# A change to a kernel

A Trainium2 kernel in raw Bass for eight cores. Each change is traced through the code before it is run; then its result is given, and at the end why.

## The inputs

From the reference program:

~~~python
D_MODEL = 1024
BATCH = 8
SEQ = 2048
DEPTH = 1
GRID_W = 64
NA_HEADS = 8
NA_HEAD_DIM = 64
NA_WIN_ROWS = 8
NA_WIN_COLS = 16
DIFF_HEADS = 4
DIFF_QK_DIM = 64
DIFF_V_DIM = 2 * DIFF_QK_DIM
Q_BLOCK = 128
MEM_TOKENS = 256
MEM_HEADS = 4
MEM_HEAD_DIM = 128
D_FF = 2816
N_BRANCH = 3
NORM_EPS = 1e-6
NA_WIDTH = NA_HEADS * NA_HEAD_DIM
DIFF_QK_WIDTH = DIFF_HEADS * 2 * DIFF_QK_DIM
DIFF_V_WIDTH = DIFF_HEADS * DIFF_V_DIM
MEM_WIDTH = MEM_HEADS * MEM_HEAD_DIM
IN_WIDTH = 3 * NA_WIDTH + 2 * DIFF_QK_WIDTH + DIFF_V_WIDTH + MEM_WIDTH
def setup_inputs(seed: int = 0) -> dict:
    key = jax.random.key(seed)
    ks = jax.random.split(key, 32)
    f32 = jnp.float32
    nrm = lambda k, shape, scale: jax.random.normal(k, shape, f32) * scale
    gain = lambda k, shape: 1.0 + 0.05 * jax.random.normal(k, shape, f32)
    L, D = DEPTH, D_MODEL
    return {
        "x": jax.random.normal(ks[0], (BATCH, SEQ, D), f32),
        "mem": jax.random.normal(ks[1], (BATCH, MEM_TOKENS, D), f32),
        "ffn1_norm": gain(ks[2], (L, D)),
        "ffn1_w_gate": nrm(ks[3], (L, D, D_FF), D ** -0.5),
        "ffn1_w_up": nrm(ks[4], (L, D, D_FF), D ** -0.5),
        "ffn1_w_down": nrm(ks[5], (L, D_FF, D), D_FF ** -0.5),
        "mix_norm": gain(ks[6], (L, D)),
        "w_in": nrm(ks[7], (L, D, IN_WIDTH), D ** -0.5),
        "na_rpb": nrm(ks[8], (L, NA_HEADS, 2 * NA_WIN_ROWS - 1, 2 * NA_WIN_COLS - 1), 0.1),
        "diff_lambda_q1": nrm(ks[9], (L, DIFF_QK_DIM), 0.1),
        "diff_lambda_k1": nrm(ks[10], (L, DIFF_QK_DIM), 0.1),
        "diff_lambda_q2": nrm(ks[11], (L, DIFF_QK_DIM), 0.1),
        "diff_lambda_k2": nrm(ks[12], (L, DIFF_QK_DIM), 0.1),
        "diff_subln": gain(ks[13], (L, DIFF_V_DIM)),
        "mem_norm": gain(ks[14], (L, D)),
        "w_mem_kv": nrm(ks[15], (L, D, 2 * MEM_WIDTH), D ** -0.5),
        "w_gate": nrm(ks[16], (L, D, N_BRANCH * D), D ** -0.5),
        "b_gate": nrm(ks[17], (L, N_BRANCH * D), 0.01),
        "w_br_na": nrm(ks[18], (L, NA_WIDTH, D), NA_WIDTH ** -0.5),
        "w_br_diff": nrm(ks[19], (L, DIFF_V_WIDTH, D), DIFF_V_WIDTH ** -0.5),
        "w_br_mem": nrm(ks[20], (L, MEM_WIDTH, D), MEM_WIDTH ** -0.5),
        "w_out": nrm(ks[21], (L, D, D), D ** -0.5),
        "ffn2_norm": gain(ks[22], (L, D)),
        "ffn2_w_gate": nrm(ks[23], (L, D, D_FF), D ** -0.5),
        "ffn2_w_up": nrm(ks[24], (L, D, D_FF), D ** -0.5),
        "ffn2_w_down": nrm(ks[25], (L, D_FF, D), D_FF ** -0.5),
        "final_norm": gain(ks[26], (D,)),
    }
~~~

## The kernel

This version passes the check below. Parts that the changes do not touch are left out, as marked.

~~~python
import contextlib
import numpy as np
import concourse.bass as bass
import concourse.mybir as mybir
from concourse.bass_utils import run_bass_kernel_spmd
F32 = mybir.dt.float32
BF16 = mybir.dt.bfloat16
AF = mybir.ActivationFunctionType
ALU = mybir.AluOpType
S = 2048
D = 1024
NT = 16
KD = 8
# ... lines 14 to 16 left out
LAM_INIT = 0.2
SLOPES = [2.0 ** (-8.0 * (i + 1) / 4) for i in range(4)]
# ... lines 19 to 22 left out
SEMS = (
    ["xa0", "xa1", "xa2", "xa3", "x1", "x2", "x3", "par", "mwq", "ident", "mem", "wkv0", "wkv1", "nab", "wout", "gfin",
     "wsl0", "wsl1", "wm0", "wm1", "out0", "out1", "out2", "out3", "eps", "setup"]
    + [f"n{s}_{k}" for s in (1, 2, 3, 4) for k in ("ss", "ln", "rstd", "hb", "tr", "hT", "ob")]
# ... lines 27 to 37 stand in the diff
        return [(kt, 5 + 4 * t + kt) for kt in range(4)]
    if t >= 14:
        return [(kt, 13 + 4 * (t - 14) + (kt - 12)) for kt in range(12, 16)]
    return [(kt, kt - t + 2) for kt in range(t - 2, t + 3)]
# ... lines 42 to 47 left out
def build_nab(rpb):
    out = np.empty((8, 21, 128, 128), np.float32)
    idx = np.arange(128)
    for v, (t, kt) in enumerate(na_variant_reps()):
        qr = 2 * t + idx // 64
# ... lines 53 to 76 left out
def build_nc():
    nc = bass.Bass("TRN2", target_bir_lowering=False)
    def din(name, shape):
        return nc.dram_tensor(name, list(shape), F32, kind="ExternalInput").ap()
# ... lines 81 to 86 left out
    wgate_d = din("w_gate", [D, 3072])
    wbr_d = [din("w_br_mem", [512, D]), din("w_br_na", [512, D]), din("w_br_diff", [512, D])]
    wout_d = din("w_out", [D, D])
    NPAR = 441
# ... lines 91 to 94 left out
    qaug_d = din("qaug", [2, 4, 512])
    corr_d = din("corr", [128, 4, 128])
# ... lines 97 to 99 left out
    hT = nc.alloc_sbuf_tensor("hT", [128, KD, S], BF16)
    par = nc.alloc_sbuf_tensor("par", [128, NPAR], F32)
    identb = nc.alloc_sbuf_tensor("identb", [128, 128], BF16)
    stat = nc.alloc_sbuf_tensor("stat", [128, 64], F32)
    epsb = nc.alloc_sbuf_tensor("epsb", [128, 1], F32)
    RB = 110592
    R = nc.alloc_sbuf_tensor("R", [128, RB // 4], F32)
    def rv(off, nbytes, dt, pat=None, **kw):
        assert off % 4 == 0 and nbytes % 4 == 0 and off + nbytes <= RB
        v = R[:, off // 4:(off + nbytes) // 4]
        if dt is not F32:
            v = v.bitcast(dt)
        if pat:
            v = v.rearrange(pat, **kw)
        return v
    banks = [nc.alloc_psum_tensor("B%d" % i, [128, 512], F32) for i in range(3)]
    pairs = [nc.alloc_psum_tensor("P%d" % i, [128, 1024], F32) for i in range(2)]
    last_bank = nc.alloc_psum_tensor("B7", [128, 512], F32)
    def bk(i):
        if 3 <= i <= 6:
            return pairs[(i - 3) // 2][:, 512 * ((i - 3) % 2):512 * ((i - 3) % 2) + 512]
        return last_bank[:, :] if i == 7 else banks[i][:, :]
    def bkb(i):
        return bk(i).bitcast(BF16)
    def kpn(w2d):
        return w2d.rearrange("(k p) n -> p k n", p=128)
# ... lines 126 to 129 left out
    sublnc = stat[:, 37:38]
# ... lines 131 to 145 left out
    oT = rv(32768, 16384, BF16, "p (k n) -> p k n", k=4)
    junk_m = rv(86144, 2048, BF16)
    SB = 55296
    qT = rv(SB, 4096, BF16)
    nq = [rv(49152 + i * 8192, 4096, BF16) for i in range(2)]
    nk = [rv(53248 + i * 8192, 4096, BF16) for i in range(2)]
    notok = [rv(65536 + i * 256, 256, BF16) for i in range(8)]
    nw = [rv(67712 + i * 2048, 2048, BF16, "p (k n) -> p k n", k=KD) for i in range(3)]
    nE = [[rv(73856 + i * 2560 + hh * 1280, 1280, BF16) for hh in range(2)] for i in range(2)]
    nv = [rv(80000 + i * 4224, 4160, BF16, "p (t h c) -> p t h c", t=NT, h=2) for i in range(2)]
    nb = [rv(88448 + i * 10752, 10752, BF16) for i in range(2)]
    nbt = [b.rearrange("p (h v q) -> p h v q", h=2, v=21) for b in nb]
    wsl = [[rv(SB + 12416 + s * 6144 + i * 2048, 2048, BF16, "p (k n) -> p k n", k=KD) for i in range(3)]
# ... lines 159 to 168 left out
    wkvs = [rv(off, 8192, BF16, "p (k n) -> p k n", k=KD) for off in (40960, 32768)]
    wmq = [rv(24576 + h * 2048, 2048, BF16, "p (k n) -> p k n", k=KD) for h in range(4)]
    mv = rv(65536, 2112, BF16, "p (t h c) -> p t h c", t=2, h=4)
    mq = [rv(49152 + h * 4096, 4096, BF16) for h in range(4)]
# ... lines 173 to 191 stand in the diff
    with contextlib.ExitStack() as es:
        sm = {n: es.enter_context(nc.semaphore(n)) for n in SEMS}
        block = es.enter_context(nc.Block())
# ... lines 195 to 199 left out
        def inverse_root(e, s, t0, nt, nth):
            e.activation(out=tmps[t0 // 4][:, t0 % 4:t0 % 4 + nt], in_=ss[:, t0:t0 + nt], func=AF.Ln, scale=1.0 / D,
                         bias=epsb[:, 0:1])._wait_ge(sm[f"n{s}_ss"], t0 + nt).then_inc(sm[f"n{s}_ln"], 1)
# ... lines 203 to 248 left out
        def dve_norm_tile(e, s, t, gcol):
            e.tensor_tensor(
# ... lines 251 to 253 left out
                op=ALU.mult)._wait_ge(sm[f"n{s}_tr"], t + 1).then_inc(sm[f"n{s}_hT"], 1)
# ... lines 255 to 263 left out
        def pool_ffn_pair(e, s, wg_d, wu_d, pi):
            sl = pi % 3
            if pi >= 3:
                e.wait_ge(sm[f"f{s}_up"], pair_done(pi - 3))
            e.dma_start(out=wgs[s][sl], in_=kpn(wg_d[:, pi * 256:(pi + 1) * 256])).then_inc(sm[f"f{s}_w{sl}"], 16)
            e.dma_start(out=wus[s][sl], in_=kpn(wu_d[:, pi * 256:(pi + 1) * 256])).then_inc(sm[f"f{s}_w{sl}"], 16)
        def pool_ffn_down(e, s, wd_d, gi):
# ... lines 271 to 274 left out
            elif s == 2:
                e.wait_ge(sm["wo_p"], 32)
# ... lines 277 to 284 left out
        def pe_ffn(e, s):
            for gi, grp in enumerate(GROUPS):
                ncg, c0, u0 = 2 * len(grp), 2 * grp[0], units_before(gi)
                for i, (cl, n) in enumerate(ffn_units(gi)):
                    u = u0 + i
                    pi, cc = grp[cl // 2], cl % 2
                    sl = pi % 3
                    pg, pu = bk(u % 2), bk(2 + u % 2)
                    if n == 0 and cc == 0:
                        e.wait_ge(sm[f"f{s}_w{sl}"], 32 * (pi // 3 + 1))
                    if u == 0 and s == 2:
                        e.wait_ge(sm["wo_x"], 32)
# ... lines 297 to 379 left out
        def act_mem_norm(e, i):
# ... lines 381 to 387 left out
            if i == 2:
                e.activation(out=tmps[0][:, 0:2], in_=ssm, func=AF.Ln, scale=1.0 / D,
                             bias=epsb[:, 0:1])._wait_ge(sm["m_ss"], 2).then_inc(sm["m_ln"], 1)
# ... lines 391 to 425 left out
        def pool_memkv(e):
# ... lines 427 to 433 left out
            e.dma_start(out=wkvs[1], in_=kpn(wkv_d[:, 512:1024])).then_inc(sm["wkv1"], 16)
# ... lines 435 to 462 left out
        def pe_mem(e):
            def project(i):
                h, n = i // 4, i % 4
                for k in range(KD):
                    ins = e.matmul(bk(2 if i in (1, 3) else 7), lhsT=wmq[h][:, k, :], rhs=hT[:, k, n * 512:(n + 1) * 512],
                                   start=(k == 0), stop=(k == KD - 1))
                    if k == 0 and i >= 2:
                        ins._wait_ge(sm["m_q"], i - 1 if i < 4 else i)
                ins.then_inc(sm["m_qp"], 1)
# ... lines 472 to 492 left out
            def turned(i):
                if i:
                    e.wait_ge(sm["m_oT"], i)
                for j in range(4):
                    ins = e.transpose(out=bkb(2)[:, j * 128:(j + 1) * 128], in_=mo[i % 2][:, j, :],
                                      identity=identb[:])
                    if j == 0:
                        ins._wait_ge(sm["m_on"], 2 * i + 2)
                ins.then_inc(sm["m_ot"], 1)
# ... lines 502 to 530 left out
        def dve_mem(e):
            def turned(i):
                e.tensor_copy(out=oT[:, i // 4, (i % 4) * 512:(i % 4 + 1) * 512], in_=bkb(2)[:, 0:512]
                              )._wait_ge(sm["m_ot"], i + 1).then_inc(sm["m_oT"], 1)
            for i in range(16):
# ... lines 536 to 549 left out
                if i:
                    turned(i - 1)
            turned(15)
        def pool_merge(e, b, c):
            sl = c % 2
# ... lines 555 to 569 stand in the diff
                ins.then_inc(sm["g_gp"], 1)
# ... lines 571 to 577 stand in the diff
                ins.then_inc(sm["g_yp"], 1)
            gate(0)
            for i in range(32):
                if i + 1 < 32:
                    gate(i + 1)
                if i == 0:
                    branch_ready()
                output(i)
        def act_merge(e, b):
            for i in range(32):
# ... lines 588 to 590 left out
                e.activation(out=sigs[b][i % 2], in_=bk(3 + i % 3), func=AF.Sigmoid, bias=par[:, bcol:bcol + 1]
                             )._wait_ge(sm["g_gp"], 32 * b + i + 1).then_inc(sm["g_sig"], 1)
        def dve_merge(e, b):
            for i in range(32):
                c, n = i // 4, i % 4
                mslice = mergedT[:, c, n * 512:(n + 1) * 512]
                e.wait_ge(sm["g_yp"], 32 * b + i + 1)
                e.tensor_tensor(out=tts[b][i % 2] if b else mslice, in0=bk(i % 3), in1=sigs[b][i % 2], op=ALU.mult
                                )._wait_ge(sm["g_sig"], 32 * b + i + 1).then_inc(sm["g_y"], 1)
# ... lines 600 to 623 stand in the diff
                e.wait_ge(sm["a_mul"], 32 * (hp - 1))
# ... lines 625 to 669 stand in the diff
                kt0, _, w = window(i)
# ... lines 671 to 677 stand in the diff
                        ins = e.matmul(bk(i % 2)[:, hh * 65:(hh + 1) * 65], lhsT=nE[i % 2][hh][:, c * 128:(c + 1) * 128],
                                       rhs=nv[hp % 2][:, kt0 + c, hh, :], start=(hh == 0 and c == 0), stop=(c == w - 1),
                                       skip_group_check=True)
# ... lines 681 to 708 stand in the diff
                w = window(i)[2]
                for hh in range(2):
                    if hh == 0:
# ... lines 712 to 740 stand in the diff
                if i % 16 == 0 and hh == 0:
                    e.wait_ge(sm["a_bias"], 8 * (hp + 1))
                E = nE[i % 2][hh][:, 0:128 * w]
                e.tensor_tensor(out=E, in0=E, in1=nbt[hp % 2][:, hh, v0:v0 + w, :].rearrange("p v q -> p (v q)"), op=ALU.mult
                                )._wait_ge(sm["a_exp"], 2 * i + hh + 1).then_inc(sm["a_mul"], 1)
            def normed(i):
                o2 = bk(i % 2)[:, 0:130].rearrange("p (h c) -> p h c", h=2)
                rc = stat[:, 44 + 2 * (i % 2):46 + 2 * (i % 2)]
                if i >= 2:
# ... lines 750 to 774 stand in the diff
                    JOB[kind, blk] = nj
                    nj += 1
        JOB["T", 16] = nj
        def load_df_w(e, h):
            li = 8 + h
            if h >= 2:
                e.wait_ge(sm["d_job"], JOB["q", 4 * h - 6] + 1)
            for i, c0 in enumerate((O_DQ, O_DK, O_DV)):
                e.dma_start(out=wsl[li % 2][i], in_=kpn(win_d[:, c0 + h * 128:c0 + (h + 1) * 128])
                            ).then_inc(sm[f"wsl{li % 2}"], 16)
        def load_df_aug(e, h):
            if h >= 2:
# ... lines 787 to 803 stand in the diff
        def pe_df(e):
            def q_mm(bank, blk, k):
                return e.matmul(bank, lhsT=wsl[(blk // 4) % 2][0][:, k, :],
                                rhs=hT[:, k, (blk % 4) * 512:(blk % 4 + 1) * 512], start=(k == 0), stop=(k == KD - 1))
            def k_mm(bank, h, n, k):
                return e.matmul(bank, lhsT=wsl[h % 2][1][:, k, :], rhs=hT[:, k, n * 512:(n + 1) * 512],
                                start=(k == 0), stop=(k == KD - 1))
            def v_mm(bank, h, g, tt, k):
# ... lines 812 to 836 stand in the diff
                if kt == 0:
                    e.wait_ge(sm["d_qr"], blk + 1)
                    if n == 0:
                        e.wait_ge(sm[f"d_aug{h % 2}"], 32 * (h // 2 + 1))
# ... lines 841 to 847 stand in the diff
                    ql, qr = dq[blk % 2][m]
                    if kt // 4 != n:
                        ins = e.matmul(ps, lhsT=kk, rhs=ql if kt // 4 < n else qr, start=True, stop=True)
                    else:
                        c = 128 * jj
                        if jj:
                            e.matmul(ps[:, 0:c], lhsT=kk, rhs=qr[:, 0:c], start=True, stop=True)
                        e.matmul(ps[:, c:512], lhsT=kk, rhs=ql[:, c:512], start=True, stop=False)
                        ins = e.matmul(ps[:, c:c + 128], lhsT=identb[:], rhs=corr[:, h, :], start=False, stop=True)
                ins.then_inc(sm["d_s"], 1)
            def values(U):
# ... lines 859 to 865 stand in the diff
                for a in range(8):
                    j, m = a // 2, a % 2
                    ins = e.matmul(banks[a // 3][:, (a % 3) * 129:(a % 3) * 129 + 129],
                                   lhsT=dE[U % 3][:, m * 512 + j * 128:m * 512 + j * 128 + 128],
                                   rhs=dv[h % 2][:, kt, 0:129], start=(kt == 0 and a % 3 == 0), stop=(kt == NT - 1),
# ... lines 871 to 875 left out
            def job_q(blk, ks):
                for k in ks:
                    ins = q_mm(bk(7), blk + 1, k)
                    if k == 0:
                        ins._wait_ge(sm["d_free"], JOB["q", blk])
                    if k == KD - 1:
                        ins.then_inc(sm["d_job"], 1)
            def job_k(blk, ks):
                for k in ks:
                    ins = k_mm(bk(7), blk // 4 + 1, blk % 4, k)
                    if k == 0:
                        ins._wait_ge(sm["d_free"], JOB["k", blk])
                    if k == KD - 1:
                        ins.then_inc(sm["d_job"], 1)
            def job_v(blk, halves):
                for i in halves:
                    for k in range(4 * (i % 2), 4 * (i % 2) + 4):
                        ins = v_mm(bk(7), blk // 4 + 1, blk % 4, i // 2, k)
                        if i == 0 and k == 0:
                            ins._wait_ge(sm["d_free"], JOB["v", blk])
                if 7 in halves:
                    ins.then_inc(sm["d_job"], 1)
            def job_t(blk):
                e.wait_ge(sm["d_wn"], blk)
                e.wait_ge(sm["d_free"], JOB["T", blk])
                for j in range(4):
                    ins = e.transpose(out=bkb(7)[:, j * 128:(j + 1) * 128], in_=wn[:, j * 128:(j + 1) * 128],
                                      identity=identb[:])
                ins.then_inc(sm["d_job"], 1)
            def jobs(U):
# ... lines 906 to 908 left out
                if blk < 12 and 5 <= kt <= 8:
                    if kt == 5 and blk % 4 == 0:
                        e.wait_ge(sm[f"wsl{(blk // 4 + 1) % 2}"], 48 * ((blk // 4 + 1) // 2 + 1))
                    job_v(blk, [2 * (kt - 5), 2 * (kt - 5) + 1])
                if blk < 12 and 10 <= kt <= 13:
# ... lines 914 to 920 stand in the diff
                e.wait_ge(sm["d_exp"], U + 1)
                if U + 2 < 256:
                    scores(U + 2)
                values(U)
                jobs(U)
            job_t(16)
        def act_df(e):
# ... lines 928 to 932 left out
            for U in range(256):
                blk, kt = U // 16, U % 16
                e.activation(out=dE[U % 3], in_=pairs[U % 2][:, :], func=AF.Exp,
                             bias=-SLOPES[blk // 4] * 512.0 * abs(kt // 4 - blk % 4)
                             )._wait_ge(sm["d_s"], U + 1).then_inc(sm["d_exp"], 1)
# ... lines 938 to 951 stand in the diff
                e.tensor_copy(out=dk[h % 2][0][0:64, c], in_=bank[0:64, :])._wait_ge(sm["d_job"], job + 1)
                e.tensor_copy(out=dk[h % 2][1][64:128, c], in_=bank[64:128, :]).then_inc(sm["d_free"], 1)
            def free_v(bank, h, g, job):
                e.tensor_copy(out=dv[h % 2][:, 4 * g:4 * g + 4, 0:128], in_=bank.rearrange("p (t c) -> p t c", t=4)
                              )._wait_ge(sm["d_job"], job + 1).then_inc(sm["d_free"], 1)
            def free_q(bank, blk, job):
                for m in range(2):
                    r = slice(64 * m, 64 * m + 64)
                    ins = e.tensor_scalar(out=dq[blk % 2][m][0][r, :], in0=bank[r, :], scalar1=0.125, scalar2=None,
                                          op0=ALU.mult)
                    if m == 0:
                        ins._wait_ge(sm["d_job"], job + 1)
                ins.then_inc(sm["d_free"], 1)
                for m in range(2):
                    r = slice(64 * m, 64 * m + 64)
                    ins = e.tensor_copy(out=dq[blk % 2][m][1][r, :], in_=dq[blk % 2][m][0][r, :]
                                        )._wait_ge(sm["d_free"], job + 1)
                ins.then_inc(sm["d_qr"], 1)
# ... lines 970 to 987 left out
            def normed(blk):
                e.tensor_tensor(out=wn.rearrange("p (j c) -> p j c", j=4), in0=dA[:, :, 0, 0:128],
                                in1=drs.unsqueeze(2).to_broadcast([128, 4, 128]), op=ALU.mult
                                )._wait_ge(sm["d_rs"], blk).then_inc(sm["d_wn"], 1)
            def free_t(blk):
# ... lines 993 to 1008 stand in the diff
                if blk < 15:
                    free_q(bk(7), blk + 1, JOB["q", blk])
                if blk < 12:
                    free_v(bk(7), blk // 4 + 1, blk % 4, JOB["v", blk])
# ... lines 1013 to 1029 left out
        def dve_final(e, t):
# ... lines 1031 to 1034 left out
            e.scalar_tensor_tensor(out=outb[t % 4], in0=xs[:, t, :], scalar=rstd[:, t:t + 1], in1=gfin,
                                   op0=ALU.mult, op1=ALU.mult)._wait_ge(sm["n4_rstd"], t + 1).then_inc(sm["n4_ob"], 1)
        def pe_out(e):
            e.wait_ge(sm["wout"], 16)
            for i in range(32):
                t, j = i // 2, i % 2
                if i >= 4:
                    e.wait_ge(sm["wo_x"], i - 3)
                elif i == 0:
                    e.wait_ge(sm["g_sig"], 96)
                elif i >= 2:
                    e.wait_ge(sm["g_y"], 93 + i)
                if t % 4 == 0 and j == 0:
                    e.wait_ge(sm["g_m"], 61 + t // 4)
# ... lines 1049 to 1052 left out
                ins.then_inc(sm["wo_p"], 1)
                if j and t >= 4:
                    pe_norm_tile(e, 3, t - 4)
        def dve_out(e):
            for i in range(32):
                t, j = i // 2, i % 2
                xt = xs[:, t, j * 512:(j + 1) * 512]
                e.tensor_tensor(out=xt, in0=bk(4 + i % 4) if i % 4 < 2 else bk(i % 4 - 2), in1=xt, op=ALU.add
                                )._wait_ge(sm["wo_p"], i + 1).then_inc(sm["wo_x"], 1)
                if j and t >= 4:
                    dve_norm_tile(e, 3, t - 4, 16)
        def pe(e):
            e.wait_ge(sm["ident"], 16)
            for t in range(4):
                pe_norm_tile(e, 1, t)
            pe_ffn(e, 1)
            pe_memkv(e)
# ... lines 1070 to 1076 stand in the diff
            pe_ffn(e, 2)
        def act(e):
            e.wait_ge(sm["eps"], 1)
            act_norm_first(e)
# ... lines 1081 to 1090 left out
            for t in range(NT):
                act_norm_tile(e, 3, t, lambda t: e.wait_ge(sm["wo_x"], 2 * t + 2))
            act_ffn(e, 2)
            act_final(e)
        def dve(e):
            e.memset(epsb[:], EPS).then_inc(sm["eps"], 1)
            e.wait_ge(sm["par"], 16)
            for t in range(4):
                dve_norm_tile(e, 1, t, 0)
            dve_ffn(e, 1)
            for t in range(12, 16):
                dve_norm_tile(e, 2, t, 8)
            dve_memkv(e)
# ... lines 1104 to 1110 stand in the diff
            dve_out(e)
            dve_ffn(e, 2)
            for t in range(13, 16):
                dve_final(e, t)
        def pool(e):
            e.dma_start(out=identb[:], in_=ident_d[:, :]).then_inc(sm["ident"], 16)
# ... lines 1117 to 1124 left out
                if c == 3:
                    load_na_bias(e, 1)
            for hp in range(1, 4):
# ... lines 1128 to 1144 stand in the diff
            pool_merge(e, 2, 1)
            e.wait_ge(sm["d_job"], JOB["T", 16] + 1)
            e.dma_start(out=wout, in_=kpn(wout_d[:, :])).then_inc(sm["wout"], 16)
# ... lines 1148 to 1150 left out
        def sp(e):
            e.dma_start(out=par[:], in_=par_d[:, :]).then_inc(sm["par"], 16)
# ... lines 1153 to 1160 left out
            e.wait_ge(sm["wo_p"], 32)
# ... lines 1162 to 1174 left out
def kernel(x, mem, ffn1_norm, ffn1_w_gate, ffn1_w_up, ffn1_w_down, mix_norm, w_in, na_rpb,
# ... lines 1176 to 1183 left out
    par = np.concatenate([
# ... lines 1185 to 1187 left out
    par = np.ascontiguousarray(par, dtype=np.float32)
# ... lines 1189 to 1209 left out
~~~

## The check

Each version is built for the chip and then run in the instruction-level simulator with its race detector on. The run must end, and the outputs must be finite and agree with the reference within bounds. A version can fail by a data race, a semaphore race, a deadlock, NaN or inf, wrong values, a read of memory that it has not written, or a refusal by the build. The simulator fills memory that was never written with NaN and refuses most reads of bytes that still belong to an earlier tile. The race detector takes semaphore waits and drains, with what follows from them, as order. Queue order serves between TensorE's matmuls and transposes, except in the row-tile case below; on another engine it does not order a compute instruction's write after an earlier compute instruction's read, whatever the distance. It also counts as data races, when nothing orders them, two engines on one PSUM bank and 32-partition quadrant, reads included; two matmuls from different row tiles of one tiling mode into one bank and quadrant; and two Pool instructions in which different Q7 cores both read or both write the same 16 partitions, the cores being counted from each operand's start partition. A wait on an engine's compute instruction covers its earlier compute instructions. Most reads of SBUF or PSUM bytes last written under another tensor's name are refused, padding included.

## Change 1, to the kernel above

~~~diff
--- before.py
+++ after.py
@@ -27,11 +27,11 @@
     + [f"f{s}_{k}" for s in (1, 2) for k in ("w0", "w1", "w2", "wd0", "wd1", "gate", "up", "silu", "glu", "down", "x")]
     + [f"m_{k}" for k in ("ss", "ln", "rstd", "nb", "tr", "nT", "k", "mk", "vp", "mv", "one",
                           "qp", "q", "s", "exp", "pv", "rc", "on", "ot", "oT")]
-    + [f"a_{k}" for k in ("w0", "w1", "w2", "one", "job", "free", "bias", "s", "exp", "mul", "pv", "rc", "on")]
-    + [f"d_{k}" for k in ("zero", "one", "con", "aug0", "aug1", "job", "free", "qr", "s", "exp", "acc", "raw", "rc", "w",
+    + [f"a_{k}" for k in ("w0", "w1", "w2", "one", "job", "free", "bias", "s", "exp", "mul", "pv", "rc", "on", "oT")]
+    + [f"d_{k}" for k in ("zero", "zero0", "con", "con1", "aug0", "aug1", "job", "free", "qr", "s", "exp", "acc", "raw", "rc", "w",
                           "ms", "ln", "rs", "wn", "oT")]
     + [f"g_{k}" for k in ("yp", "gp", "sig", "y", "m")]
-    + ["lam", "lamx", "wo_p", "wo_x"]
+    + ["subln", "lam", "lamx", "wo_p", "wo_x"]
 )
 def na_key_tiles(t):
     if t <= 1:
@@ -173,19 +173,22 @@
     mE = [rv(80000 + i * 2048, 2048, BF16) for i in range(2)]
     mo = [rv(85120 + i * 1024, 1024, BF16, "p (j c) -> p j c", j=4) for i in range(2)]
     mrc = [stat[:, 4 * i:4 * i + 4] for i in range(2)]
-    wbrs = [rv(49152 + i * 1024, 1024, BF16, "p (k n) -> p k n", k=4) for i in range(2)]
-    wgts = [rv(51200 + i * 2048, 2048, BF16, "p (k n) -> p k n", k=KD) for i in range(2)]
-    sigs = [[rv(off + i * 2048, 2048, F32) for i in range(2)] for off in (55296, 55296, 71680)]
-    tts = [[rv(off + i * 2048, 2048, F32) for i in range(2)] for off in (59392, 59392, 75776)]
+    wmo = [49152, 92544, 49152]
+    wbrs = [[rv(o + i * 1024, 1024, BF16, "p (k n) -> p k n", k=4) for i in range(2)] for o in wmo]
+    wgts = [[rv(o + 2048 + i * 2048, 2048, BF16, "p (k n) -> p k n", k=KD) for i in range(2)] for o in wmo]
+    sigs = [[rv(off + i * 2048, 2048, F32) for i in range(2)] for off in (55296, 57344, 71680)]
+    tts = [[rv(off + i * 2048, 2048, F32) for i in range(2)] for off in (59392, 61440, 75776)]
     dk = [[rv(49152 + (2 * b + m) * 4096, 4096, BF16) for m in range(2)] for b in range(2)]
     wn = rv(65536, 1024, BF16)
     corr = rv(66560, 1024, BF16, "p (h q) -> p h q", h=4)
     dv = [rv(80000 + b * 4224, 4224, BF16, "p (t c) -> p t c", t=NT) for b in range(2)]
-    dE = [rv(off, 2048, BF16) for off in (88448, 90496, 106912)]
-    dq = [[[rv(92544 + ((b * 2 + m) * 2 + v) * 1024, 1024, BF16) for v in range(2)] for m in range(2)] for b in range(2)]
-    dAf = rv(100736, 4128, F32)
+    dqo = [88448, 98688]
+    dqa = [rv(o, 4096, BF16) for o in dqo]
+    dq = [[[rv(o + (2 * m + v) * 1024, 1024, BF16) for v in range(2)] for m in range(2)] for o in dqo]
+    dE = [rv(92544 + i * 2048, 2048, BF16) for i in range(3)]
+    dAf = rv(102784, 4128, F32)
     dA = dAf.rearrange("p (j m c) -> p j m c", j=4, m=2)
-    dsq = rv(104864, 2048, F32, "p (j c) -> p j c", j=4)
+    dsq = rv(106912, 2048, F32, "p (j c) -> p j c", j=4)
     drc = stat[:, 0:8].rearrange("p (j m) -> p j m", j=4)
     dms, dln, drs = stat[:, 8:12], stat[:, 12:16], stat[:, 16:20]
     wout = rv(SB, 16384, BF16, "p (k n) -> p k n", k=KD)
@@ -555,15 +558,15 @@
             if c >= 2:
                 e.wait_ge(sm["g_yp"], 32 * b + 4 * (c - 1))
             g0 = GIDX[b] * 1024 + c * 128
-            e.dma_start(out=wgts[sl], in_=kpn(wgate_d[:, g0:g0 + 128])).then_inc(sm[f"wm{sl}"], 16)
-            e.dma_start(out=wbrs[sl], in_=kpn(wbr_d[b][:, c * 128:(c + 1) * 128])).then_inc(sm[f"wm{sl}"], 16)
+            e.dma_start(out=wgts[b][sl], in_=kpn(wgate_d[:, g0:g0 + 128])).then_inc(sm[f"wm{sl}"], 16)
+            e.dma_start(out=wbrs[b][sl], in_=kpn(wbr_d[b][:, c * 128:(c + 1) * 128])).then_inc(sm[f"wm{sl}"], 16)
         def pe_merge(e, b, branch_ready):
             def gate(i):
                 c, n = i // 4, i % 4
                 if n == 0:
                     e.wait_ge(sm[f"wm{c % 2}"], 32 * (4 * b + c // 2 + 1))
                 for k in range(KD):
-                    ins = e.matmul(bk(3 + i % 3), lhsT=wgts[c % 2][:, k, :], rhs=hT[:, k, n * 512:(n + 1) * 512],
+                    ins = e.matmul(bk(3 + i % 3), lhsT=wgts[b][c % 2][:, k, :], rhs=hT[:, k, n * 512:(n + 1) * 512],
                                    start=(k == 0), stop=(k == KD - 1))
                     if k == 0 and i >= 3:
                         ins._wait_ge(sm["g_sig"], 32 * b + i - 2)
@@ -571,7 +574,7 @@
             def output(i):
                 c, n = i // 4, i % 4
                 for k in range(4):
-                    ins = e.matmul(bk(i % 3), lhsT=wbrs[c % 2][:, k, :], rhs=oT[:, k, n * 512:(n + 1) * 512],
+                    ins = e.matmul(bk(i % 3), lhsT=wbrs[b][c % 2][:, k, :], rhs=oT[:, k, n * 512:(n + 1) * 512],
                                    start=(k == 0), stop=(k == 3))
                     if k == 0 and i >= 3:
                         ins._wait_ge(sm["g_y"], 32 * b + i - 2)
@@ -600,24 +603,18 @@
                 if b:
                     e.tensor_tensor(out=mslice, in0=tts[b][i % 2], in1=mslice, op=ALU.add
                                     )._wait_ge(sm["g_y"], 32 * b + i + 1).then_inc(sm["g_m"], 1)
-        NAJ = {("p", 0, i): i for i in range(12)}
-        NAT = {}
-        for i in range(64):
-            hp, t = i // 16, i % 16
-            if t % 4 != 1 and hp < 3:
-                NAT[i] = ("p", hp + 1, t - (t + 2) // 4)
-            elif t % 4 == 1 and i > 1:
-                NAT[i] = ("T", (i - 5) // 4, 0)
-            if i in NAT:
-                NAJ[NAT[i]] = len(NAJ)
-        NAJ["T", 15, 0] = len(NAJ)
+        def pieces(i):
+            t = i % 16
+            if i < 48:
+                return [(12 + i // 16 * 12 + c // 8, c % 8) for c in range(6 * t, 6 * t + 6)]
+            return [(48 + c // 8, c % 8) for c in range(9 * t // 2, 9 * (t + 1) // 2)]
         def window(i):
             kts = na_key_tiles(i % 16)
             return kts[0][0], kts[0][1], len(kts)
         def load_na_w(e, hp):
             for i, c0 in enumerate((O_NQ, O_NK, O_NV)):
                 if hp:
-                    e.wait_ge(sm["a_job"], NAJ["p", hp - 1, 4 * i + 3] + 1)
+                    e.wait_ge(sm["a_job"], 12 * (hp - 1) + 4 * i + 4)
                 e.dma_start(out=nw[i], in_=kpn(win_d[:, c0 + hp * 128:c0 + (hp + 1) * 128])).then_inc(sm[f"a_w{i}"], 16)
         def load_na_bias(e, hp):
             if hp >= 2:
@@ -625,45 +622,53 @@
             e.dma_start(out=nbt[hp % 2], in_=nab_d[2 * hp:2 * hp + 2].rearrange("h v k q -> k h v q")
                         ).then_inc(sm["nab"], 16)
         def pe_na(e):
-            def bank(job):
-                return bk((7, 2)[job % 2])
-            def project(hp, p, job):
-                w, n = p // 4, p % 4
-                if n == 0:
-                    e.wait_ge(sm[f"a_w{w}"], 16 * (hp + 1))
-                if job >= 2:
-                    e.wait_ge(sm["a_free"], job - 1)
+            def piece(job, p):
+                bank = bk((7, 2)[job % 2])
+                hp, w, n = job // 12, job % 12 // 4, job % 4
+                if job < 48:
+                    wt, wsem, wcount = nw[w], f"a_w{w}", 16 * (hp + 1)
+                else:
+                    w = (1, 2, 0)[(job - 48) // 4]
+                    wt, wsem, wcount = wsl[0][w], "wsl0", 48
+                if p == 0 and n == 0:
+                    e.wait_ge(sm[wsem], wcount)
                 if w < 2:
-                    for k in range(KD):
-                        ins = e.matmul(bank(job), lhsT=nw[w][:, k, :], rhs=hT[:, k, n * 512:(n + 1) * 512],
-                                       start=(k == 0), stop=(k == KD - 1))
+                    ins = e.matmul(bank, lhsT=wt[:, p, :], rhs=hT[:, p, n * 512:(n + 1) * 512], start=(p == 0), stop=(p == 7))
+                    if p == 0 and job >= 2:
+                        ins._wait_ge(sm["a_free"], job - 1)
                 else:
-                    for tt in range(4):
-                        t = 4 * n + tt
-                        for k in range(KD):
-                            ins = e.matmul(bank(job)[:, tt * 128:(tt + 1) * 128], lhsT=hT[:, k, t * 128:(t + 1) * 128],
-                                           rhs=nw[2][:, k, :], start=(k == 0), stop=(k == KD - 1))
-                ins.then_inc(sm["a_job"], 1)
-            def turned(g, job):
-                e.wait_ge(sm["a_free"], job - 1)
-                e.wait_ge(sm["a_on"], 4 * g + 4)
+                    t = 4 * n + p // 2
+                    for k in range(4 * (p % 2), 4 * (p % 2) + 4):
+                        ins = e.matmul(bank[:, (p // 2) * 128:(p // 2 + 1) * 128], lhsT=hT[:, k, t * 128:(t + 1) * 128],
+                                       rhs=wt[:, k, :], start=(k == 0), stop=(k == KD - 1))
+                        if p == 0 and k == 0 and job >= 2:
+                            ins._wait_ge(sm["a_free"], job - 1)
+                if p == 7:
+                    ins.then_inc(sm["a_job"], 1)
+            def turned(g, bank):
                 for j in range(4):
-                    ins = e.transpose(out=bank(job).bitcast(BF16)[:, j * 128:(j + 1) * 128], in_=notok[4 * (g % 2) + j],
-                                      identity=identb[:])
-                ins.then_inc(sm["a_job"], 1)
+                    ins = e.transpose(out=bank.bitcast(BF16)[:, j * 128:(j + 1) * 128],
+                                      in_=notok[4 * (g % 2) + j], identity=identb[:])
+                    if j == 0:
+                        ins._wait_ge(sm["a_on"], 4 * g + 4)
+                return ins
             def scores(i):
                 hp, t = i // 16, i % 16
                 kt0, _, w = window(i)
                 if t == 0:
-                    e.wait_ge(sm["a_free"], NAJ["p", hp, 7] + 1)
-                if i:
-                    e.wait_ge(sm["a_exp"], 2 * i)
+                    e.wait_ge(sm["a_free"], 12 * hp + 8)
                 for c in range(w):
                     kt = kt0 + c
                     for hh in range(2):
                         r = slice(64 * hh, 64 * hh + 64)
+                        if i >= 7 and c == 4 and hh == 0:
+                            e.wait_ge(sm["a_oT"], (i - 3) // 4)
                         ins = e.matmul(pairs[hh][:, c * 128:(c + 1) * 128], lhsT=nk[hp % 2][r, kt * 128:(kt + 1) * 128],
                                        rhs=nq[hp % 2][r, t * 128:(t + 1) * 128], start=True, stop=True)
+                        if i and c == 0 and hh == 0:
+                            ins._wait_ge(sm["a_exp"], 2 * i)
+                if i % 4 == 2 and i >= 6:
+                    ins = turned(i // 4 - 1, pairs[0][:, 768:1024])
                 ins.then_inc(sm["a_s"], 1)
             def values(i):
                 hp = i // 16
@@ -671,7 +676,7 @@
                 if i >= 2:
                     e.wait_ge(sm["a_on"], i - 1)
                 if i % 16 == 0:
-                    e.wait_ge(sm["a_free"], NAJ["p", hp, 11] + 1)
+                    e.wait_ge(sm["a_free"], 12 * hp + 12)
                     e.wait_ge(sm["a_one"], 2)
                 for hh in range(2):
                     for c in range(w):
@@ -681,28 +686,28 @@
                         if c == 0:
                             ins._wait_ge(sm["a_mul"], 2 * i + hh + 1)
                 ins.then_inc(sm["a_pv"], 1)
-            for p in range(12):
-                if p == 1:
+            for job in range(12):
+                if job == 1:
                     e.wait_ge(sm["g_y"], 30)
-                project(0, p, p)
+                for p in range(8):
+                    piece(job, p)
             e.wait_ge(sm["g_sig"], 32)
             scores(0)
             for i in range(64):
                 if i < 63:
                     scores(i + 1)
-                if i in NAT:
-                    kind, a, p = NAT[i]
-                    if kind == "p":
-                        project(a, p, NAJ[NAT[i]])
-                    else:
-                        turned(a, NAJ[NAT[i]])
+                for job, p in pieces(i):
+                    piece(job, p)
                 values(i)
-            turned(15, NAJ["T", 15, 0])
+            e.wait_ge(sm["a_free"], 56)
+            turned(15, bk(2)[:, 0:256]).then_inc(sm["a_s"], 1)
         def act_na(e):
             def bias(hp, c0, c1):
                 if c0 == 0:
                     e.wait_ge(sm["nab"], 16 * (hp + 1))
                 e.activation(out=nb[hp % 2][:, c0:c1], in_=nb[hp % 2][:, c0:c1], func=AF.Exp).then_inc(sm["a_bias"], 1)
+            def turned(g, bank):
+                e.activation(out=oT[:, g // 4, (g % 4) * 512:(g % 4 + 1) * 512], in_=bank.bitcast(BF16), func=AF.Copy).then_inc(sm["a_oT"], 1)
             for c in range(8):
                 bias(0, 672 * c, 672 * c + 672)
             for i in range(64):
@@ -712,29 +717,61 @@
                         e.wait_ge(sm["a_s"], i + 1)
                     e.activation(out=nE[i % 2][hh][:, 0:128 * w], in_=pairs[hh][:, 0:128 * w], func=AF.Exp
                                  ).then_inc(sm["a_exp"], 1)
+                if i % 4 == 2 and i >= 6:
+                    turned(i // 4 - 1, pairs[0][:, 768:1024])
                 if i < 48 and i % 16 >= 8:
                     c = i % 16 - 8
                     bias(i // 16 + 1, 672 * c, 672 * c + 672)
+            e.wait_ge(sm["a_s"], 65)
+            turned(15, bk(2)[:, 0:256])
         def dve_na(e):
-            def bank(job):
-                return bk((7, 2)[job % 2])
-            def free(kind, hp, p):
-                job = NAJ[kind, hp, p]
-                if kind == "T":
-                    e.tensor_copy(out=oT[:, hp // 4, (hp % 4) * 512:(hp % 4 + 1) * 512],
-                                  in_=bank(job).bitcast(BF16)[:, 0:512]
+            def free(job):
+                bank = bk((7, 2)[job % 2])
+                hp, w, n = job // 12, job % 12 // 4, job % 4
+                c = slice(n * 512, (n + 1) * 512)
+                if job >= 48:
+                    free_diff(bank, job)
+                elif w == 0:
+                    e.tensor_scalar(out=nq[hp % 2][:, c], in0=bank, scalar1=0.125, scalar2=None, op0=ALU.mult
+                                    )._wait_ge(sm["a_job"], job + 1).then_inc(sm["a_free"], 1)
+                elif w == 1:
+                    e.tensor_copy(out=nk[hp % 2][:, c], in_=bank)._wait_ge(sm["a_job"], job + 1).then_inc(sm["a_free"], 1)
+                else:
+                    e.tensor_copy(out=nv[hp % 2][:, 4 * n:4 * n + 4, :, 0:64],
+                                  in_=bank.rearrange("p (t h c) -> p t h c", t=4, h=2)
                                   )._wait_ge(sm["a_job"], job + 1).then_inc(sm["a_free"], 1)
-                elif p < 4:
-                    e.tensor_scalar(out=nq[hp % 2][:, p * 512:(p + 1) * 512], in0=bank(job), scalar1=0.125, scalar2=None,
-                                    op0=ALU.mult)._wait_ge(sm["a_job"], job + 1).then_inc(sm["a_free"], 1)
-                elif p < 8:
-                    e.tensor_copy(out=nk[hp % 2][:, (p - 4) * 512:(p - 3) * 512], in_=bank(job)
+            def zero_diff(step):
+                if step == 0:
+                    e.wait_ge(sm["a_mul"], 96)
+                    e.memset(dqa[0], 0.0).then_inc(sm["d_zero0"], 1)
+                    e.memset(dv[0][:, :, 128:129], 1.0).then_inc(sm["d_zero0"], 1)
+                if step == 1:
+                    e.memset(dk[0][0][64:128, :], 0.0).then_inc(sm["d_zero0"], 1)
+                if step == 2:
+                    e.memset(dk[0][1][0:64, :], 0.0).then_inc(sm["d_zero0"], 1)
+            def free_diff(bank, job):
+                w, n = (job - 48) // 4, job % 4
+                c = slice(n * 512, (n + 1) * 512)
+                if job == 52:
+                    e.wait_ge(sm["d_zero0"], 4)
+                if w == 0:
+                    e.tensor_copy(out=dk[0][0][0:64, c], in_=bank[0:64, :])._wait_ge(sm["a_job"], job + 1)
+                    e.tensor_copy(out=dk[0][1][64:128, c], in_=bank[64:128, :]).then_inc(sm["a_free"], 1)
+                elif w == 1:
+                    e.tensor_copy(out=dv[0][:, 4 * n:4 * n + 4, 0:128], in_=bank.rearrange("p (t c) -> p t c", t=4)
                                   )._wait_ge(sm["a_job"], job + 1).then_inc(sm["a_free"], 1)
                 else:
-                    g = p - 8
-                    e.tensor_copy(out=nv[hp % 2][:, 4 * g:4 * g + 4, :, 0:64],
-                                  in_=bank(job).rearrange("p (t h c) -> p t h c", t=4, h=2)
-                                  )._wait_ge(sm["a_job"], job + 1).then_inc(sm["a_free"], 1)
+                    for m in range(2):
+                        r = slice(64 * m, 64 * m + 64)
+                        ins = e.tensor_scalar(out=dq[0][m][0][r, :], in0=bank[r, :], scalar1=0.125, scalar2=None,
+                                              op0=ALU.mult)
+                        if m == 0:
+                            ins._wait_ge(sm["a_job"], job + 1)
+                    ins.then_inc(sm["a_free"], 1)
+                    for m in range(2):
+                        r = slice(64 * m, 64 * m + 64)
+                        ins = e.tensor_copy(out=dq[0][m][1][r, :], in_=dq[0][m][0][r, :])._wait_ge(sm["a_free"], job + 1)
+                    ins.then_inc(sm["d_qr"], 1)
             def weighted(i, hh):
                 hp = i // 16
                 _, v0, w = window(i)
@@ -750,25 +787,27 @@
                     e.wait_ge(sm["a_on"], i - 1)
                 e.reciprocal(out=rc, in_=o2[:, :, 64])._wait_ge(sm["a_pv"], i + 1).then_inc(sm["a_rc"], 1)
                 if i >= 8:
-                    e.wait_ge(sm["a_job"], NAJ["T", i // 4 - 2, 0] + 1)
+                    e.wait_ge(sm["a_s"], 4 * (i // 4 - 2) + 7)
                 e.tensor_tensor(out=notok[i % 8].rearrange("p (h c) -> p h c", h=2), in0=o2[:, :, 0:64],
                                 in1=rc.unsqueeze(2).to_broadcast([128, 2, 64]), op=ALU.mult
                                 )._wait_ge(sm["a_rc"], i + 1).then_inc(sm["a_on"], 1)
             e.wait_ge(sm["g_y"], 32)
             for b in range(2):
                 e.memset(nv[b][:, :, :, 64:65], 1.0).then_inc(sm["a_one"], 1)
-            for p in range(12):
-                free("p", 0, p)
+            for job in range(12):
+                free(job)
             for i in range(65):
                 if i < 64:
                     weighted(i, 0)
                     weighted(i, 1)
                 if i:
+                    for job, p in pieces(i - 1):
+                        if p == 7:
+                            free(job)
                     normed(i - 1)
-                    if i - 1 in NAT:
-                        free(*NAT[i - 1])
-            free("T", 15, 0)
-        JOB, nj = {}, 9
+                    if i >= 48:
+                        zero_diff(i - 48)
+        JOB, nj = {}, 0
         for blk in range(16):
             for kind in ("q", "v", "k", "T"):
                 if (kind == "q" and blk < 15) or (kind in ("v", "k") and blk < 12) or (kind == "T" and blk):
@@ -787,17 +826,12 @@
                 e.wait_ge(sm["d_acc"], 12 * (h - 1))
             e.dma_start(out=dk[h % 2][0][64:68, :], in_=kaug_d[h]).then_inc(sm[f"d_aug{h % 2}"], 16)
             e.dma_start(out=dk[h % 2][1][0:4, :], in_=kaug_d[h]).then_inc(sm[f"d_aug{h % 2}"], 16)
-        def load_df_con(e):
-            e.dma_start(out=corr, in_=corr_d).then_inc(sm["d_con"], 16)
-            e.wait_ge(sm["d_zero"], 2)
-            for b in range(2):
-                for v in range(2):
-                    e.dma_start(out=dq[b][0][v][64:68, :], in_=qaug_d[v]).then_inc(sm["d_con"], 16)
-                    e.dma_start(out=dq[b][1][v][0:4, :], in_=qaug_d[v]).then_inc(sm["d_con"], 16)
+        def load_df_con(e, b):
+            for v in range(2):
+                e.dma_start(out=dq[b][0][v][64:68, :], in_=qaug_d[v]).then_inc(sm[f"d_con{b or ''}"], 16)
+                e.dma_start(out=dq[b][1][v][0:4, :], in_=qaug_d[v]).then_inc(sm[f"d_con{b or ''}"], 16)
+            load_df_aug(e, b)
         def pool_df(e):
-            e.wait_ge(sm["d_zero"], 6)
-            load_df_aug(e, 0)
-            load_df_aug(e, 1)
             for h in range(2, 4):
                 load_df_w(e, h)
                 load_df_aug(e, h)
@@ -812,25 +846,6 @@
                 t = 4 * g + tt
                 return e.matmul(bank[:, tt * 128:(tt + 1) * 128], lhsT=hT[:, k, t * 128:(t + 1) * 128],
                                 rhs=wsl[h % 2][2][:, k, :], start=(k == 0), stop=(k == KD - 1))
-            def first_head():
-                e.wait_ge(sm["wsl0"], 48)
-                e.wait_ge(sm["g_sig"], 64)
-                for n in range(4):
-                    for k in range(KD):
-                        ins = k_mm(bk(3 + n), 0, n, k)
-                    ins.then_inc(sm["d_job"], 1)
-                for g in range(4):
-                    for tt in range(4):
-                        for k in range(KD):
-                            ins = v_mm(bk(3 + (4 + g) % 5), 0, g, tt, k)
-                            if g and tt == 0 and k == 0:
-                                ins._wait_ge(sm["d_free"], g)
-                    ins.then_inc(sm["d_job"], 1)
-                for k in range(KD):
-                    ins = q_mm(bk(6), 0, k)
-                    if k == 0:
-                        ins._wait_ge(sm["d_free"], 4)
-                ins.then_inc(sm["d_job"], 1)
             def scores(U):
                 blk, kt = U // 16, U % 16
                 h, n, jj = blk // 4, blk % 4, kt % 4
@@ -841,7 +856,11 @@
                         if h:
                             e.wait_ge(sm["d_free"], JOB["k", blk - 1] + 1)
                 if U == 0:
-                    e.wait_ge(sm["d_con"], 144)
+                    e.wait_ge(sm["d_con"], 80)
+                    e.wait_ge(sm["a_free"], 57)
+                    e.wait_ge(sm["g_sig"], 64)
+                if U == 16:
+                    e.wait_ge(sm["d_con1"], 64)
                 for m in range(2):
                     ps = pairs[U % 2][:, 512 * m:512 * m + 512]
                     kk = dk[h % 2][m][:, kt * 128:(kt + 1) * 128]
@@ -859,7 +878,6 @@
                 blk, kt = U // 16, U % 16
                 h = blk // 4
                 if U == 0:
-                    e.wait_ge(sm["d_one"], 2)
                     e.wait_ge(sm["g_y"], 64)
                 if kt == 0 and blk % 4 == 0 and h:
                     e.wait_ge(sm["d_free"], JOB["v", blk - 1] + 1)
@@ -914,7 +932,6 @@
                     job_k(blk, [2 * (kt - 10), 2 * (kt - 10) + 1])
                 if blk and kt == 15:
                     job_t(blk)
-            first_head()
             scores(0)
             scores(1)
             for U in range(256):
@@ -938,14 +955,6 @@
                 if blk and kt == 6:
                     block_end(blk)
             block_end(16)
-        def dve_df_con(e):
-            e.wait_ge(sm["a_mul"], 128)
-            e.wait_ge(sm["lam"], 5)
-            e.memset(rv(92544, 8192, BF16), 0.0).then_inc(sm["d_zero"], 1)
-            e.tensor_scalar(out=sublnc, in0=par[:, 440:441], scalar1=1.0 - LAM_INIT, scalar2=None, op0=ALU.mult
-                            ).then_inc(sm["d_zero"], 1)
-            for b in range(2):
-                e.memset(dv[b][:, :, 128:129], 1.0).then_inc(sm["d_one"], 1)
         def dve_df(e):
             def free_k(bank, h, n, job):
                 c = slice(n * 512, (n + 1) * 512)
@@ -993,16 +1002,16 @@
                 h, n = (blk - 1) // 4, (blk - 1) % 4
                 e.tensor_scalar(out=oT[:, h, n * 512:(n + 1) * 512], in0=bkb(7)[:, 0:512], scalar1=sublnc, scalar2=None,
                                 op0=ALU.mult)._wait_ge(sm["d_job"], JOB["T", blk] + 1).then_inc(sm["d_free"], 1)
-            e.wait_ge(sm["g_yp"], 64)
+            e.tensor_scalar(out=sublnc, in0=par[:, 440:441], scalar1=1.0 - LAM_INIT, scalar2=None, op0=ALU.mult
+                            ).then_inc(sm["subln"], 1)
+            e.memset(dqa[1], 0.0).then_inc(sm["d_zero"], 1)
+            e.memset(dv[1][:, :, 128:129], 1.0).then_inc(sm["d_zero"], 1)
             e.wait_ge(sm["g_m"], 32)
-            for b in range(2):
-                e.memset(dk[b][0][64:128, :], 0.0).then_inc(sm["d_zero"], 1)
-                e.memset(dk[b][1][0:64, :], 0.0).then_inc(sm["d_zero"], 1)
-            for n in range(4):
-                free_k(bk(3 + n), 0, n, n)
-            for g in range(4):
-                free_v(bk(3 + (4 + g) % 5), 0, g, 4 + g)
-            free_q(bk(6), 0, 8)
+            e.memset(dk[1][0][64:128, :], 0.0).then_inc(sm["d_zero"], 1)
+            e.memset(dk[1][1][0:64, :], 0.0).then_inc(sm["d_zero"], 1)
+            e.wait_ge(sm["lam"], 5)
+            e.wait_ge(sm["d_zero"], 4)
+            e.wait_ge(sm["subln"], 1)
             for blk in range(16):
                 if blk:
                     block_end(blk)
@@ -1070,7 +1079,7 @@
             pe_mem(e)
             pe_merge(e, 0, lambda: e.wait_ge(sm["m_oT"], 16))
             pe_na(e)
-            pe_merge(e, 1, lambda: e.wait_ge(sm["a_free"], NAJ["T", 15, 0] + 1))
+            pe_merge(e, 1, lambda: e.wait_ge(sm["a_oT"], 16))
             pe_df(e)
             pe_merge(e, 2, lambda: e.wait_ge(sm["d_free"], JOB["T", 16] + 1))
             pe_out(e)
@@ -1104,7 +1113,6 @@
             dve_mem(e)
             dve_merge(e, 0)
             dve_na(e)
-            dve_df_con(e)
             dve_merge(e, 1)
             dve_df(e)
             dve_merge(e, 2)
@@ -1128,17 +1136,21 @@
                 load_na_w(e, hp)
                 if hp >= 2:
                     load_na_bias(e, hp)
-            e.wait_ge(sm["a_s"], 48)
+            e.wait_ge(sm["a_job"], 48)
+            load_df_w(e, 0)
+            e.wait_ge(sm["a_pv"], 48)
+            e.wait_ge(sm["a_mul"], 96)
             pool_merge(e, 1, 0)
             pool_merge(e, 1, 1)
-            e.wait_ge(sm["a_job"], NAJ["p", 3, 11] + 1)
-            load_df_w(e, 0)
+            e.wait_ge(sm["d_zero0"], 4)
+            load_df_con(e, 0)
+            e.wait_ge(sm["g_gp"], 33)
+            e.dma_start(out=corr, in_=corr_d).then_inc(sm["d_con"], 16)
+            load_df_w(e, 1)
             for c in range(2, KD):
                 pool_merge(e, 1, c)
-                if c == 2:
-                    load_df_con(e)
-                if c == 4:
-                    load_df_w(e, 1)
+            e.wait_ge(sm["d_zero"], 4)
+            load_df_con(e, 1)
             pool_df(e)
             e.wait_ge(sm["d_acc"], 36)
             pool_merge(e, 2, 0)
~~~

### Trace

1. Inventory, in diff order.
- Semaphores: adds `a_oT`, `d_zero0`, `d_con1`, `subln`; drops `d_one`.
- Layout: `wbrs`/`wgts` become per branch (b=1 at 92544..98688); `sigs[1]` 57344, `tts[1]` 61440; `dq` 88448 and 98688; `dE` 92544..98688; `dAf` 102784; `dsq` 106912..108960.
- `pieces(i)` replaces `NAJ`/`NAT`: projections run in eighths on banks 7 and 2; jobs 48..56 are differential head 0.
- Transposes move into `scores`, to `pairs[0][:, 768:1024]` (bank 4); ACT copies them to `oT`, counted by `a_oT`.
- DVE: `zero_diff`, `free_diff`; `JOB` starts at 0; `first_head` and `dve_df_con` go.
- Pool: new load order; `load_df_con(e, b)`.

2. Semaphores. The printed lists sum to 26+28+22+20+14+20+5+5 = 140, under the 256 on the core, of which some are reserved. `f"d_con{b or ''}"` gives `d_con` and `d_con1`, both listed.

3. Piece counts. For i<48 each i takes 6 pieces: i=0 gives job 12 pieces 0..5, and i=47 ends with c=95, job 47 piece 7. For i≥48, t=0 gives c 0..3, t=1 gives 4..8, t=15 gives 67..71, which is job 56 piece 7. Nine jobs fit exactly: four k, four v, one q.

4. Can a piece wait for ever? Job j waits `a_free` j-1, so job j-2 must be freed. Job j-2 ends nine pieces before job j starts, hence in an earlier iteration i' ≤ i-1. DVE frees it at step i'+1 after `weighted(i'+1)`, which needs `scores(i'+1)`, already issued in iteration i'. The free stands before `normed(i')`. At a head change, `values(16)` waits `a_free` 24; job 23 ends at i=15 and is freed in DVE step 16, which needs `scores(16)` and `a_bias` 16. There is no cycle.

5. Weights. Pool waits `a_job` 48 before `load_df_w(e, 0)` puts `wsl[0]` (67712..73856) over `nw`. Job 47 is the last reader of `nw`. PE waits `wsl0` 48 at job 48. Closed.

6. Transposes in bank 4. Scores use columns up to 640 and the transpose uses 768..1023. Does PE write bank 4 while ACT reads it? `turned(0)` goes out in `scores(6)`. `scores(7)` waits `a_exp` 14, which precedes the ACT copy, but it enters bank 4 only at c=4, after `a_oT` (7-3)//4 = 1. At i=14 (w=4) that wait is skipped, yet `scores(11)` already took `a_oT` 2. After i=14, tiles 15, 0 and 1 have w=4 and stay out of bank 4; `scores(18)` waits 3. The K=64 score matmuls and the full-height transposes are of different tiling modes, so the stated row-tile case does not arise.

7. Last transposes in bank 4: `turned(14)` is read by ACT at i=62, and `scores(63)` has w=4 and no `a_oT` wait. `gate(1)` of branch 1 writes bank 4. Is it free? `values(63)` waits `a_mul` 128, which follows exp 128 on ACT; that exp follows the copy, and a wait on an engine's compute instruction covers its earlier compute instructions. Ordered. `turned(15)` uses bank 2 after `a_free` 56 (job 55 is on bank 2) and `a_on` 64; it raises `a_s` to 65. `output(2)` reuses bank 2 after `a_oT` 16. The increments are fifteen from i=6..62 plus one.

8. Does `notok` get overwritten early? `normed(8)` waits `a_s` 7, the end of `scores(6)`, which read slots 0..3. `normed(12)` waits 11; `normed(60)` waits 59. `turned(1)` in `scores(10)` needs `a_on` 8, from `values(7)`, already issued. No deadlock.

9. Early writes for head 0. `dqa[0]` and `dE`/`wgts[1]` lie in `nb[0]`, last read by DVE at `a_mul` 96: DVE and Pool both wait for it. `dv[0]` lies over `nv[0]`; `zero_diff(0)` follows `normed(47)`, which waited `a_pv` 48. `dk[0]` lies over `nq[0]`/`nk[0]`; its memsets follow `normed(48)` and `a_pv` 49, beyond head pair 2's scores. `dk[0]` no longer meets the branch 1 weights.

10. `free_diff`: job 48 finishes at i=49 and is freed in step 50, before `zero_diff(2)`. k goes to partitions 0:64 and 64:128, the memsets to the opposite halves: disjoint. Job 52 waits `d_zero0` 4, set in step 50, so it cannot hang in step 57. Job 56's q rows overwrite `dqa[0]` zeros after that wait; its second copy waits `a_free` 57. The q rows also differ from the DMA rows 64:68 and 0:4.

11. Pool loads. `load_df_con(e, 0)` follows `d_zero0` 4. `corr` (66560..67584) covers `notok` 4..7, read by `turned(15)`; `g_gp` 33 follows it on PE. `wsl[1]` covers `nE`, finished by the same point. `d_con` reaches 64+16 = 80, the awaited value.

12. Branch 1 scratch: `sigs[1]` and `tts[1]` cover `nq[1]`/`nk[1]`. ACT writes after `g_gp` 33 and DVE after `g_yp` 33, both after all scores. `dk[1]` then covers `sigs[1]`/`tts[1]`, and its memsets wait `g_m` 32. `dqa[1]` overlaps `nb[1]`; DVE got there through `g_yp` 64, and PE had waited `a_mul` 128. Closed.

13. Removed waits. `d_one`: `dv[0]` ones are covered by `a_free` 57 before `scores(0)`, `dv[1]` ones by later `d_free`. Gate banks are covered by `g_sig` 64, output banks by `g_y` 64, bank 7 by `a_free` 57. `d_qr` still gets its first increment, now from job 56. `dE` over `wgts[1]`: ACT waits `d_s`, after PE's merge reads.

14. `JOB` from 0: `d_job` and `d_free` both lose nine, so the offsets agree. `job_q(0)` waits `d_free` ≥ 0, which is trivially met.

15. `sublnc` (`stat` column 37) is now written before the `lam` wait. Lines 126 to 129 and the lambda code are left out, so whether a lambda step touches that column cannot be read; nothing printed shows a clash. The readers of `sublnc` wait `subln` 1.

16. Pool waits `d_zero` 4 after its last branch 1 load, so DVE can finish `dve_merge(e, 1)` and supply it; `scores(16)` waits `d_con1` 64 and its dk rows wait `d_aug1` at the next head. No cycle.

17. Weighing: no printed line gives a failure. The riskiest new access is ACT's read of bank 4 beside the scores; `e.wait_ge(sm["a_oT"], (i - 3) // 4)` closes it, with `a_exp` 128 closing the tail. A pass is expected, the unseen lambda lines being the main remainder.

Verdict before the run: it passes the check (chance of passing: 83 in 100).

### Result

The version passed the check. It also gave the right result on a Trainium2 chip.

## Why change 1 passed

A near version failed with a data race:

~~~text
PsumBankConflict: PSUM bank conflict (core 0): PE WRITE(P0) and the earlier Activation READ(P0) both use PSUM bank 4, partitions 0-31, and nothing orders them: the earlier instruction is Activation instruction #278 and engine PE is only synchronized with Activation instructions through #277.
Prior Instruction I-13937 : ACT Activation out=[dt.bfloat16@R_set+16384:[[55296, 128], [1, 512]]] in=[dt.bfloat16@P0_set+1536:[[2048, 128], [1, 512]], 0, 1, 0] func=ActivationFunctionType.Copy  update:S[a_oT]++1
[cut]
~~~

From that version to this one (the hunks that bear on the fault; 10 others are left out):

~~~diff
--- before.py
+++ after.py
@@ -658,10 +658,10 @@
                 if t == 0:
                     e.wait_ge(sm["a_free"], 12 * hp + 8)
-                if i % 4 == 3 and i >= 7:
-                    e.wait_ge(sm["a_oT"], (i - 7) // 4 + (1 if i > 7 else 0))
                 for c in range(w):
                     kt = kt0 + c
                     for hh in range(2):
                         r = slice(64 * hh, 64 * hh + 64)
+                        if i >= 7 and c == 4 and hh == 0:
+                            e.wait_ge(sm["a_oT"], (i - 3) // 4)
                         ins = e.matmul(pairs[hh][:, c * 128:(c + 1) * 128], lhsT=nk[hp % 2][r, kt * 128:(kt + 1) * 128],
                                        rhs=nq[hp % 2][r, t * 128:(t + 1) * 128], start=True, stop=True)
@@ -700,7 +700,6 @@
                     piece(job, p)
                 values(i)
-            e.wait_ge(sm["a_exp"], 128)
-            e.wait_ge(sm["a_oT"], 15)
-            turned(15).then_inc(sm["a_s"], 1)
+            e.wait_ge(sm["a_free"], 56)
+            turned(15, bk(2)[:, 0:256]).then_inc(sm["a_s"], 1)
         def act_na(e):
             def bias(hp, c0, c1):
@@ -721,10 +719,10 @@
                                  ).then_inc(sm["a_exp"], 1)
                 if i % 4 == 2 and i >= 6:
-                    turned(i // 4 - 1)
+                    turned(i // 4 - 1, pairs[0][:, 768:1024])
                 if i < 48 and i % 16 >= 8:
                     c = i % 16 - 8
                     bias(i // 16 + 1, 672 * c, 672 * c + 672)
             e.wait_ge(sm["a_s"], 65)
-            turned(15)
+            turned(15, bk(2)[:, 0:256])
         def dve_na(e):
             def free(job):
~~~

The change puts the transposed attention output of groups 0 to 14 in bank 4, columns 768 to 1023 of `pairs[0]`. The fifth score block of an interior tile also writes bank 4, at columns 512 to 639. ACT copies group 0 out after its exponentials of i=6, while `scores(7)` may already be issuing. The existing wait, `a_exp` 14, covers ACT only up to the second exponential of i=6; the copy comes after it.

`e.wait_ge(sm["a_oT"], (i - 3) // 4)` at `c == 4` gives 1 at i=7 and 2 at i=11, so the copy is done first. The scores of a tile with four blocks stay out of bank 4; where such a tile also issues a transpose into bank 4 (i=14, 30, 46 and 62), an earlier `scores` has already waited for the previous copy, as `scores(11)` did with 2 for i=14. The near version used `(i - 7) // 4 + (1 if i > 7 else 0)`, which is 0 at i=7. Its message fits: the ACT output at `R_set+16384` in bf16 is byte 32768, the start of `oT`, hence group 0, and PE is ordered only through #277, one before the copy. The writer's own line is cut. PE ordered through the instruction just before the copy is what `a_exp` 14 gives, and `a_exp` 16 in `scores(8)` would cover the copy, so the write falls in `scores(7)`, whose only write to bank 4 is the `c == 4` matmul with `hh == 0`.

The deciding rule comes from the check and the message: a wait covers earlier ACT instructions, not a later one. The Trainium skill's PSUM page says a TensorE write and a ScalarE read of one bank and quadrant collide.

At the tail, `turned(15, bk(2)[:, 0:256])` keeps the last copy off bank 4, which `gate(1)` writes before `branch_ready`; the bank that the near version used there is not printed, and the message shown does not report that place.

The trace in hindsight. Step 6 decided it: it named the copy that follows `a_exp` 14 and closed it with `a_oT` (7-3)//4 = 1. Step 7 closed the tail with `a_mul` 128 for group 14 and bank 2 for group 15. Step 15 rested on left-out `lambda` lines; the pass shows no clash on `sublnc` in the checked run. The remaining closures, such as `d_zero0` reaching 4 in step 50 and `d_con` reaching 80, recount correctly. The chip run, given as correct, is separate evidence from the simulator pass.

To carry over. When another engine's copy out of a PSUM bank is added after the instruction whose semaphore the next writer already awaits, check that the first later write to that bank waits for the copy itself or, directly or through another engine, for a later compute instruction of the copying engine, and compute the wait value for the first trip as well as the steady one.
